# Conditioned transformer block with attention, Fourier mixing and a feed-forward part

A Trainium2 kernel in raw Bass, and a series of changes to it. Each change is traced through the code, then its result is given.

The sync engine streams weight tiles into the eight slots of `raw` in the fixed order `STREAM`. ScalarE writes a rounded high part into `wh`, VectorE writes the remainder into `wl`, and for each tile outside `MODS` PE sums three products (high by high, high by low, low by high) in PSUM. Between the splits VectorE accumulates further columns of `w_ada` with `mac`, and position tables such as `SQX`, `XTR` and `MOD_COLS` place normalisation, transposes, modulation and attention steps at chosen tiles. GpSimd computes the reciprocal norms. Counting semaphores such as `raw_full`, `wl_done`, `gemm_done`, `misc_full` and `misc_free` order the engines.

## The inputs

The reference program's inputs, by name, type and shape:

~~~text
x: float32 [1, 256, 2048]
c: float32 [1, 2048]
ctx: float32 [1, 256, 2048]
c_ctx: float32 [2048]
w_ada: float32 [1, 2048, 12288]
b_ada: float32 [1, 12288]
norm1_g: float32 [1, 2048]
w_in: float32 [1, 2048, 8192]
q_norm_g: float32 [1, 128]
k_norm_g: float32 [1, 128]
w_attn_o: float32 [1, 2048, 2048]
w_fourier: float32 [1, 1024, 2048]
w_out: float32 [1, 2048, 2048]
norm2_g: float32 [1, 2048]
w1: float32 [1, 2048, 8192]
w2: float32 [1, 8192, 2048]
final_norm_g: float32 [2048]
~~~

## The kernel

This version passes the check below. Parts that the changes do not touch are left out, as marked.

~~~python
from contextlib import ExitStack
import numpy as np
import concourse.bass as bass
from concourse import mybir
F32 = mybir.dt.float32
F32R = mybir.dt.float32r
ALU = mybir.AluOpType
ACT = mybir.ActivationFunctionType
AX = mybir.AxisListType
P = 128
D = 2048
T = 256
TB = T // P
KT = D // P
HD = 128
NH = 16
NKV = 4
QPK = NH // NKV
DFF = 4 * D
FW = 1024
FG = 256
NC = 1024
HC = 512
EPS = 1e-6
SCALE = HD ** -0.5
K0, V0, FO0, GA0, GF0 = 2048, 2560, 3072, 4096, 6144
RAW = 8
SPL = 4
AHEAD = 2
CHUNKS = [("K", 8), ("V", 8), ("F", 16), ("Q0", 16), ("Q1", 16), ("GA0", 16), ("GA1", 16),
          ("GF0", 16), ("GF1", 16), ("A0", 16), ("B0", 8), ("A1", 16), ("B1", 8), ("O0", 16), ("O1", 16)]
CI = {name: i for i, (name, _) in enumerate(CHUNKS)}
MODS = ["S0", "C0", "S1", "C1"]
MOD_BANKS = {"S0": (0, 1), "C0": (2, 3), "S1": (4, 7), "C1": (4, 7)}
K_AMONG = {("S1", 9): 1, ("S1", 15): 1}
# ... lines 36 to 42 left out
MODS_END = len(TILES)
for _name, _n in CHUNKS:
    TILES += [(_name, k) for k in range(_k if _name == "K" else 0, _n)]
LAST = {name: m for m, (name, _) in enumerate(TILES)}
FIRST = {name: TILES.index((name, 0)) for name in LAST}
# ... lines 48 to 50 left out
N2 = DFF // P * (D // NC)
CI1 = len(CHUNKS)
ADA_COLS = [6, 7, 8, 9, 4, 5, 10, 11]
STREAM = []
ADA_AT = {}
ADA_END = {}
_units, _n = 0.0, 0
for _m, (_name, _k) in enumerate(TILES):
    STREAM.append(("M", _m, 0))
    _units += 0.0 if _m < MODS_END else 2.0 if _name in "KV" else 1.0
    ADA_AT[_m] = []
    while _n < 128 and _n < _units * 0.6:
        ADA_AT[_m].append(_n)
        STREAM.append(("A", _n // KT, _n % KT))
        if _n % KT == KT - 1:
            ADA_END[_m] = _n // KT
        _n += 1
assert _n == 128
S1 = len(STREAM)
STREAM_AT = {("M", m): i for i, (kind, m, _) in enumerate(STREAM) if kind == "M"}
SQX = {8 + 2 * n: n for n in range(4)}
XN = {16 + n: n for n in range(4)}
TAB_K = 21
MOD_COLS = {LAST[name] + (2 if p < 3 else 1): p for p, name in enumerate(MODS)}
XTR = {22 + 2 * n: (("x", "c")[n % 2], n // 2) for n in range(16)}
FOUR1 = {FIRST["Q0"] + 1 + d: d for d in range(8)}
FOUR2 = {FIRST["Q0"] + 9 + g: g for g in range(4)}
KTR = {FIRST["V"] + 6 + t: t for t in range(4)}
ROPE_Q = {FIRST[f"Q{c}"] + 17 + g: (c, g) for c in range(2) for g in range(4)}
QTR = {FIRST[f"Q{c}"] + 19 + g: (c, g) for c in range(2) for g in range(4)}
UNITS = NH * TB
SLOT0 = FIRST["Q1"] + 8
SLOTS = {SLOT0 + 2 * u: u for u in range(UNITS + 3)}
OH = {SLOT0 + 2 * UNITS + 1 + g: g for g in range(4)}
OL = {SLOT0 + 2 * (UNITS + 2) + g: g for g in range(4)}
MTR = {FIRST["B0"] + 10 + g: (0, g) for g in range(4)} | {FIRST["O0"] + 1 + g: (1, g) for g in range(4)}
XS_NOW = 3
G1_LOAD, G2_LOAD, X_LOAD = FIRST["Q0"] + 24, FIRST["A0"] + 4, FIRST["A1"] + 20
ADA_SUM = {m + 1: jc for m, jc in ADA_END.items()}
ADA_SUM = {min(m, M1 - 1): jc for m, jc in ADA_SUM.items()}
MISC = [("vec", 0)]
# ... lines 92 to 123 left out
HI = [("f", g) for g in range(4)] + [("o", g) for g in range(4)]
HI += [("m", k) for k in MTR.values()] + [("xs", k) for k in range(KT)]
HI_AT = {key: i + 1 for i, key in enumerate(HI)}
def block_program(nc, x, c, ctx_, c_ctx, w_ada, b_ada, norm1_g, w_in, q_norm_g, k_norm_g,
                  w_attn_o, w_fourier, w_out, norm2_g, w1, w2, final_norm_g,
                  identity, dft, rope_c, rope_s, out):
    with ExitStack() as stack:
# ... lines 131 to 138 left out
        def place(name, shape, dt, region, skip=0):
            return nc.alloc_sbuf_tensor_at(name, shape, dt, offset=where[region] + skip)
        def little(name, shape, dt=F32):
            t = nc.alloc_sbuf_tensor_at(name, shape, dt, offset=small[0])
            n = 4
            for d in shape[1:]:
                n *= d
            small[0] += (n + 31) // 32 * 32
            return t
# ... lines 148 to 226 left out
        nb = little("nb", [P, UNITS])
        rsum = little("rsum", [P, UNITS])
        rinv = little("rinv", [P, UNITS])
        print(small[0], nc.sbuf_usable_end)
        assert small[0] <= nc.sbuf_usable_end, (small[0], nc.sbuf_usable_end)
        bank = [stack.enter_context(nc.psum_tensor(f"bank{i}", [P, HC], F32)) for i in range(8)]
        def sem(name):
            return stack.enter_context(nc.semaphore(name))
        vec_in = sem("vec_in")
        x_in = sem("x_in")
        ctx_in = sem("ctx_in")
        ident_in = sem("ident_in")
        dft_in = sem("dft_in")
        rope_in = sem("rope_in")
        raw_full = [sem(f"raw_full{i}") for i in range(RAW)]
        g1_in = sem("g1_in")
        g2_in = sem("g2_in")
        xr_in = sem("xr_in")
        fg_in = sem("fg_in")
        stored = sem("stored")
# ... lines 247 to 296 left out
        def misc_wait_full(eng, key):
            b, n = MISC_AT[key]
            eng.wait_ge(misc_full[b], n + 1)
            return bank[b]
        def misc_wait_freed(eng, key):
            b, n = MISC_AT[key]
            eng.wait_ge(misc_free[b], n + 1)
        def wait_bank(eng, ci, last, b):
            if b < 3:
                eng.wait_ge(bank_full, 3 * ci + b + 1)
            else:
                eng.wait_ge(gemm_done, last + 1)
        @block.sync
        def _(sp):
            def slot_free(s):
                if s < RAW:
                    return
                kind, a, k = STREAM[s - RAW]
                if kind == "M":
                    sp.wait_ge(wl_done, a + 1)
                else:
                    sp.wait_ge(mac_step, a * KT + k + 1)
            def tile_source(m):
                name, k = TILES[m]
                r = slice(k * P, (k + 1) * P)
                if name in MODS:
                    chunk = "SC".index(name[0]) * 2 + int(name[1])
                    return w_ada[r, chunk * NC:(chunk + 1) * NC]
                if name in "KV":
                    col = K0 if name == "K" else V0
                    return w_in[2 * k * P:2 * (k + 1) * P, col:col + HC].rearrange("(t p) n -> p t n", p=P)
                col0 = {"F": FO0, "Q0": 0, "Q1": NC, "GA0": GA0, "GA1": GA0 + NC, "GF0": GF0, "GF1": GF0 + NC}
                if name in col0:
                    return w_in[r, col0[name]:col0[name] + NC]
                n = int(name[1])
                return {"A": w_attn_o, "B": w_fourier, "O": w_out}[name[0]][r, n * NC:(n + 1) * NC]
            for s, (kind, a, k) in enumerate(STREAM):
                if kind == "M" and a == G1_LOAD:
                    b, n = MISC_AT["four2", 3]
                    sp.wait_ge(misc_full[b], n + 1)
                    sp.dma_start(g1row[:], b_ada[2 * D:3 * D].partition_broadcast(P)).then_inc(g1_in, 16)
                if kind == "M" and a == G2_LOAD:
                    sp.wait_ge(pv_done, UNITS)
                    sp.dma_start(g2row[:], b_ada[5 * D:6 * D].partition_broadcast(P)).then_inc(g2_in, 16)
                if kind == "M" and a == X_LOAD:
                    sp.wait_ge(gemm_done, LAST["A1"] + 1)
                    sp.dma_start(x1[:], x.rearrange("(b p) n -> p b n", p=P)).then_inc(xr_in, 16)
                slot_free(s)
                if kind == "M":
                    src = tile_source(a)
                else:
                    src = w_ada[k * P:(k + 1) * P, ADA_COLS[a] * NC:(ADA_COLS[a] + 1) * NC]
                dst = raw[:, s % RAW, :]
                if kind == "M" and TILES[a][0] in "KV":
                    dst = dst.rearrange("p (t n) -> p t n", t=2)
                sp.dma_start(dst, src).then_inc(raw_full[s % RAW], 16)
            def load_w1(i, k):
                s = S1 + k
                if isinstance(i, int) and i == 0 and k < RAW:
                    slot_free(s)
                else:
                    sp.wait_ge(wl_done, i * KT + (M1 + k - RAW + 1))
                sp.dma_start(raw[:, s % RAW, :], w1[k * P:(k + 1) * P, bass.ts(i, NC)])\
                    .then_inc(raw_full[s % RAW], 16)
# ... lines 361 to 365 left out
            with nc.sync.Fori(0, N2 // 8) as g:
                for j in range(8):
                    sp.wait_ge(wl_done, g * 8 + (M2 + j - RAW + 1))
                    sp.dma_start(raw[:, (S1 + j) % RAW, :],
                                 w2[bass.ds(g * 512 + (j // 2) * P, P), (j % 2) * NC:(j % 2 + 1) * NC])\
                        .then_inc(raw_full[(S1 + j) % RAW], 16)
            sp.wait_ge(x1_ready, 8)
            sp.dma_start(fgrow[:], final_norm_g.partition_broadcast(P)).then_inc(fg_in, 16)
            for b in range(TB):
                sp.wait_ge(res_ready, b + 1)
                sp.dma_start(out[b * P:(b + 1) * P, :], res[:, b, :]).then_inc(stored, 16)
            sp.wait_ge(stored, 16 * TB)
        @block.gpsimd
        def _(pool):
            nc.gpsimd.memset(ones[:], 1.0).then_inc(const_set, 1)
            nc.gpsimd.memset(cc4[:, 4 * KT:].bitcast(F32), 0.0).then_inc(const_set, 1)
            nc.gpsimd.memset(half_neg[:], -0.5).then_inc(const_set, 1)
            pool.wait_ge(const_set, 3)
            steps = [0]
            def then(ins):
                steps[0] += 1
                ins.then_inc(pool_step, 1)
                pool.wait_ge(pool_step, steps[0])
            def rstd(result, total, mean, width, n):
                then(nc.gpsimd.tensor_scalar(mean, total, 1.0 / width, EPS, ALU.mult, ALU.add))
                return nc.gpsimd.tensor_tensor(result, mean, half_neg[:, 0:n], ALU.pow)
            pool.wait_ge(sqx_ready, 4)
            rstd(rsx[:], ssx[:], msum[:, 0:4], D, 4).then_inc(rstd_ready, 1)
            pool.wait_ge(sqk_ready, 16)
            pool.wait_ge(rstd_ready, 1)
            rstd(rsk[:], ssk[:], msum[:], HD, 16).then_inc(rstd_ready, 1)
            for ch in range(2):
                pool.wait_ge(sqq_ready, 16 * (ch + 1))
                pool.wait_ge(rstd_ready, 2 + ch)
                then(rstd(rsq[:, ch, :], ssq[:, ch, :], msum[:], HD, 16))
                then(nc.gpsimd.tensor_scalar(qs[:, ch, :], rsq[:, ch, :], SCALE, None, ALU.mult))
                nc.gpsimd.tensor_scalar(nqs[:, ch, :], qs[:, ch, :], -1.0, None, ALU.mult).then_inc(rstd_ready, 1)
            for parts, result, seen, n in ((ss1, rs1, sq1_ready, 4), (ss2, rs2, sq2_ready, 5)):
                pool.wait_ge(seen, 8)
                pool.wait_ge(rstd_ready, n)
                then(nc.gpsimd.tensor_tensor(parts[:, :, 0:2], parts[:, :, 0:2], parts[:, :, 2:4], ALU.add))
                then(nc.gpsimd.tensor_tensor(msum2[:, 0:2], parts[:, :, 0], parts[:, :, 1], ALU.add))
                rstd(result[:], msum2[:, 0:2], msum2[:, 2:4], D, 2).then_inc(rstd_ready, 1)
        @block.scalar
        def _(act):
            act.dma_start(ident[:], identity).then_inc(ident_in, 16)
            for r in (0, 2):
                act.dma_start(pair_sum[r:r + 2, :], identity[0:2, 0:2]).then_inc(ident_in, 16)
            act.dma_start(rows[0:16, :], c.rearrange("(r n) -> r n", n=P)).then_inc(vec_in, 16)
            act.dma_start(rows[16:32, :], c_ctx.rearrange("(r n) -> r n", n=P)).then_inc(vec_in, 16)
            act.dma_start(rows[32:48, :], norm1_g.rearrange("(r n) -> r n", n=P)).then_inc(vec_in, 16)
            act.dma_start(rows[48:64, :], norm2_g.rearrange("(r n) -> r n", n=P)).then_inc(vec_in, 16)
            act.dma_start(rows[64:96, :], b_ada[0:2 * D].rearrange("(r n) -> r n", n=P)).then_inc(vec_in, 16)
            act.dma_start(rows[96:128, :], b_ada[3 * D:5 * D].rearrange("(r n) -> r n", n=P)).then_inc(vec_in, 16)
            act.dma_start(xt[:], x.rearrange("(b p) n -> p b n", p=P)).then_inc(x_in, 16)
            act.dma_start(ct[:], ctx_.rearrange("(b p) n -> p b n", p=P)).then_inc(ctx_in, 16)
            act.dma_start(ropeC[:], rope_c.rearrange("(b p) n -> p b n", p=P)).then_inc(rope_in, 16)
            act.dma_start(ropeS[:], rope_s.rearrange("(b p) n -> p b n", p=P)).then_inc(rope_in, 16)
            act.dma_start(gq[:, 0, :], q_norm_g.partition_broadcast(P)).then_inc(rope_in, 16)
            act.dma_start(gq[:, 1, :], k_norm_g.partition_broadcast(P)).then_inc(rope_in, 16)
            act.dma_start(dft_sb[:], dft.rearrange("(b p) n -> p b n", p=P)).then_inc(dft_in, 16)
            b0 = misc_wait_full(act, ("vec", 0))
            nc.scalar.activation(cols[:], b0[:, 0:P], ACT.Copy).then_inc(misc_free[MISC_AT["vec", 0][0]], 1)
            misc_wait_freed(act, ("vec", 0))
            nc.scalar.activation(th[:], cols[:, 0:2 * KT].rearrange("p (v k) -> p v k", v=2), ACT.Tanh, scale=0.5)\
                .then_inc(tanh_ready, 1)
            act.wait_ge(cc_ready, 1)
            nc.scalar.activation(cc4[:, 0:4 * KT].rearrange("p (k v) -> p k v", v=4)[:, :, 0:2], cc[:], ACT.Copy)\
                .then_inc(cc4_hi, 1)
            def split_hi(m_wait, slot_wait, s, m, n_raw):
                act.wait_ge(raw_full[s % RAW], n_raw)
                if slot_wait is not None:
                    act.wait_ge(gemm_done, slot_wait)
                nc.scalar.activation(wh[:, m % SPL, :], raw[:, s % RAW, :], ACT.Copy).then_inc(wh_done, 1)
            def modulate_hi(k):
                act.wait_ge(gain_ready, 1 if k < 4 else 2)
                for src, dst, vv in ((xhT, hT, 0), (chT, cT, 1)):
                    misc_wait_freed(act, (("x", "c")[vv], k))
                    for f in (2 * k, 2 * k + 1):
                        nc.scalar.activation(dst[0][:, f, :], src[:, f, :], ACT.Identity,
                                             bias=mods[:, 0, f, vv:vv + 1], scale=gain1[:, f, vv:vv + 1])\
                            .then_inc(h_hi, 1)
            def evacuate(name, func, dest, **kw):
                for b in range(4):
                    wait_bank(act, CI[name], LAST[name], b)
                    nc.scalar.activation(dest(b), bank[b][:], func, **kw).then_inc(bank_free, 1)
            def cut(t, col):
                return lambda b: t[:, b % 2, col + b // 2 * HC:col + (b // 2 + 1) * HC]
            def squares(src, junk, total, seen, n):
                for h in range(4):
                    if n + h:
                        act.wait_ge(seen, n + h)
                    nc.scalar.activation(junk(h), src(h), ACT.Square, accum_out=total(h)).then_inc(seen, 1)
            def post(m):
                name, k = TILES[m]
                if m in SQX:
                    n = SQX[m]
                    t, arrived = ((xt, x_in), (ct, ctx_in))[n // 2]
                    act.wait_ge(arrived, 16)
                    if n:
                        act.wait_ge(sqx_ready, n)
                    nc.scalar.activation(junk_x[:], t[:, n % 2, :], ACT.Square, accum_out=ssx[:, n:n + 1])\
                        .then_inc(sqx_ready, 1)
                if name in MODS and k == KT - 1:
                    p = MODS.index(name)
                    act.wait_ge(gemm_done, m + 1)
                    if p:
                        misc_wait_full(act, ("mod", p - 1))
                    for half in range(2):
                        nc.scalar.activation(modrow[:, half * HC:(half + 1) * HC], bank[MOD_BANKS[name][half]][0:4, :],
                                             ACT.Copy).then_inc(modrow_ready, 1)
                if m in XTR:
                    key = XTR[m]
                    b = misc_wait_full(act, key)
                    dst = {"x": xhT, "c": chT}[key[0]]
                    nc.scalar.activation(dst[:, 2 * key[1]:2 * key[1] + 2, :].rearrange("p f t -> p (f t)"), b[:],
                                         ACT.Copy).then_inc(misc_free[MISC_AT[key][0]], 1)
                if m == LAST["K"]:
                    misc_wait_freed(act, ("x", 7))
                    evacuate("K", ACT.Copy, lambda b: kraw[:, b, :])
                if 0 <= m - LAST["K"] - 1 < 4:
                    t = m - LAST["K"] - 1
                    if t == 0:
                        act.wait_ge(bank_free, 4 * CI["K"] + 4)
                        act.wait_ge(const_set, 3)
                    squares(lambda h: kraw[:, t, h * HD:(h + 1) * HD], lambda h: krot[:, t, h * HD:(h + 1) * HD],
                            lambda h: ssk[:, 4 * t + h:4 * t + h + 1],
                            sqk_ready, 4 * t)
                if m == LAST["V"]:
                    misc_wait_freed(act, ("c", 7))
                    evacuate("V", ACT.Copy, lambda b: v[:, b, :])
                if m in KTR:
# ... lines 498 to 584 left out
                                                 accum_out=ss1[:, b % 2, 2 * ch + b // 2:2 * ch + b // 2 + 1])\
                                .then_inc(sq1_ready, 1)
            def modulate2_hi(g):
                b = misc_wait_full(act, ("xs", g))
                for j in range(2):
                    f = 2 * g + j
                    nc.scalar.activation(h2T[0][:, f, :], b[:, j * T:(j + 1) * T], ACT.Identity,
                                         bias=mods2[:, 0, f:f + 1], scale=gain2[:, f:f + 1]).then_inc(hi_done, 1)
            for m, (name, k) in enumerate(TILES):
                if name == "K":
                    modulate_hi(k)
                s = STREAM_AT["M", m]
                split_hi(m, m - SPL + 1 if m >= SPL else None, s, m, 16 * (s // RAW + 1))
                if m >= AHEAD:
                    post(m - AHEAD)
            def hi_1(i, k):
                s = S1 + k
                split_hi(None, i * KT + (M1 + k - SPL + 1), s, k, i * (16 * KT // RAW) + 16 * (s // RAW + 1))
            def hidden(i, g):
                act.wait_ge(hT_full, i * 4 + (g + 1))
                nc.scalar.activation(hid[:, bass.ds(i * 8 + 2 * g, 2), :], bank[4 + g][:].rearrange("p (f t) -> p f t", f=2),
                                     ACT.Square).then_inc(hid_ready, 1)
            for k in range(KT):
                hi_1(0, k)
                if k < AHEAD:
                    post(M1 - AHEAD + k)
                if k == AHEAD - 1:
# ... lines 612 to 620 left out
            def hi_2(g, j):
                s = S1 + j
                if j % 4 == 0:
                    q = j // 4
                    if not (isinstance(g, int) and g == 0):
                        act.wait_ge(gemm_done, g * 8 + (M2 + j - 4))
                    nc.scalar.activation(hidS[0][:, q, :, :], hid[:, bass.ds(g * 4 + 2 * q, 2), :], ACT.Copy)\
                        .then_inc(hs_hi, 1)
                split_hi(None, g * 8 + (M2 + j - SPL + 1), s, j,
                         g * (16 * 8 // RAW) + 16 * ((s + (M2 - M1)) // RAW + 1))
# ... lines 631 to 646 left out
        def _(dve):
            steps = [0]
            def then(ins):
                steps[0] += 1
                ins.then_inc(dve_step, 1)
                dve.wait_ge(dve_step, steps[0])
            dve.wait_ge(tanh_ready, 1)
            then(nc.vector.tensor_scalar(th[:], th[:], 1.0, 0.5, ALU.add, ALU.mult))
            nc.vector.tensor_tensor(cc[:].rearrange("p k v -> p v k"), th[:],
                                    cols[:, 0:2 * KT].rearrange("p (v k) -> p v k", v=2), ALU.mult).then_inc(cc_ready, 1)
            dve.wait_ge(cc4_hi, 1)
            cc4_k = cc4[:, 0:4 * KT].rearrange("p (k v) -> p k v", v=4)
            nc.vector.tensor_tensor(cc4_k[:, :, 2:4], cc[:], cc4_k[:, :, 0:2].bitcast(F32), ALU.subtract)\
                .then_inc(cc4_ready, 1)
            def rope_tables(which):
                pair = gq[:, which, :].rearrange("p (j two) -> p j two", two=2)
                for t in range(TB):
                    then(nc.vector.tensor_tensor(tabC[:, t, :], ropeC[:, t, :], gq[:, which, :], ALU.mult))
                    s_in = ropeS[:, t, :].rearrange("p (j two) -> p j two", two=2)
                    s_out = tabS[:, t, :].rearrange("p (j two) -> p j two", two=2)
                    for e in range(2):
                        then(nc.vector.tensor_tensor(s_out[:, :, e], s_in[:, :, e], pair[:, :, 1 - e], ALU.mult))
            def mod_columns(p):
                half, kind = divmod(p, 2)
                b = misc_wait_full(dve, ("mod", p))
                f = slice(8 * half, 8 * half + 8)
                bias = cols[:, 64 + 16 * kind + 8 * half:72 + 16 * kind + 8 * half]
                mine = b[:, 0:16].rearrange("p (f v) -> p f v", v=2)
                for vv in range(2):
                    ins = nc.vector.tensor_tensor(mods[:, kind, f, vv], mine[:, :, vv], bias, ALU.add)
                    if vv == 0:
                        then(ins)
                ins.then_inc(misc_free[MISC_AT["mod", p][0]], 1)
                if kind == 1:
                    misc_wait_freed(dve, ("mod", p))
                    for vv in range(2):
                        g = cols[:, 32 + 8 * half:40 + 8 * half]
                        ins = nc.vector.scalar_tensor_tensor(gain1[:, f, vv], mods[:, 1, f, vv], 1.0, g, ALU.add, ALU.mult)
                        if vv == 0:
                            then(ins)
                    ins.then_inc(gain_ready, 1)
            def modulate_lo(k):
                for vv, (src, dst) in enumerate(((xhT, hT), (chT, cT))):
                    n = 2 * k + vv
                    misc_wait_freed(dve, (("x", "c")[vv], k))
                    dve.wait_ge(gain_ready, 1 if k < 4 else 2)
                    if n >= 2:
                        dve.wait_ge(h_lo, n - 1)
                    for j in range(2):
                        f = 2 * k + j
                        nc.vector.tensor_scalar(hmod[:, vv, j, :], src[:, f, :], gain1[:, f, vv:vv + 1],
                                                mods[:, 0, f, vv:vv + 1], ALU.mult, ALU.add).then_inc(h_tmp, 1)
                    dve.wait_ge(h_tmp, 2 * n + 2)
                    dve.wait_ge(h_hi, 2 * n + 2)
                    nc.vector.tensor_tensor(dst[1][:, 2 * k:2 * k + 2, :], hmod[:, vv, :, :],
                                            dst[0][:, 2 * k:2 * k + 2, :].bitcast(F32), ALU.subtract).then_inc(h_lo, 1)
            def split_lo(n_wh, s, m):
                dve.wait_ge(wh_done, n_wh)
                nc.vector.tensor_tensor(wl[:, m % SPL, :], raw[:, s % RAW, :], wh[:, m % SPL, :].bitcast(F32), ALU.subtract)\
                    .then_inc(wl_done, 1)
            def mac(j):
                jc, k = divmod(j, KT)
                s = STREAM.index(("A", jc, k))
                dve.wait_ge(raw_full[s % RAW], 16 * (s // RAW + 1))
                if k == 0:
                    if jc == 0:
                        dve.wait_ge(gemm_done, MODS_END)
                        misc_wait_full(dve, ("mod", 3))
                    if jc >= 2:
                        misc_wait_full(dve, ("ada", jc - 2, 0 if jc < 6 else 1))
                    nc.vector.tensor_scalar(acc[:, jc % 2, :], raw[:, s % RAW, :], cc[:, k, 0:1], None, ALU.mult)\
                        .then_inc(mac_step, 1)
                else:
                    dve.wait_ge(mac_step, j)
                    nc.vector.scalar_tensor_tensor(acc[:, jc % 2, :], raw[:, s % RAW, :], cc[:, k, 0:1], acc[:, jc % 2, :],
                                                   ALU.mult, ALU.add).then_inc(mac_step, 1)
            def rotate(src, dst, t, n):
                c_b = tabC[:, t, :].unsqueeze(1).to_broadcast([P, n, HD])
                s_b = tabS[:, t, :].rearrange("p (j two) -> p j two", two=2)
                s4 = src.rearrange("p (h j two) -> p h j two", h=n, two=2)
                d4 = dst.rearrange("p (h j two) -> p h j two", h=n, two=2)
                for e in range(2):
                    then(nc.vector.tensor_tensor(d4[:, :, :, e], s4[:, :, :, 1 - e],
                                                 s_b[:, :, e].unsqueeze(1).to_broadcast([P, n, HD // 2]), ALU.mult))
                s3 = src.rearrange("p (h d) -> p h d", h=n)
                then(nc.vector.tensor_tensor(s3, s3, c_b, ALU.mult))
                return nc.vector.tensor_tensor(dst, dst, src, ALU.add)
            def cut(t, col):
                return lambda b: t[:, b % 2, col + b // 2 * HC:col + (b // 2 + 1) * HC]
            def post(m):
                if m in XN:
                    n = XN[m]
                    dve.wait_ge(rstd_ready, 1)
                    t = (xt, ct)[n // 2]
                    nc.vector.tensor_scalar(t[:, n % 2, :], t[:, n % 2, :], rsx[:, n:n + 1], None, ALU.mult)\
                        .then_inc(xn_ready, 1)
                if m == TAB_K:
                    dve.wait_ge(rope_in, 64)
                    rope_tables(1)
                if m in MOD_COLS and MOD_COLS[m] < 3:
                    mod_columns(MOD_COLS[m])
                if m in ADA_SUM:
                    jc = ADA_SUM[m]
                    if jc < 4:
                        kind, half = divmod(jc, 2)
# ... lines 752 to 756 left out
                        if kind == 1:
                            misc_wait_freed(dve, ("ada", jc, 0))
                            nc.vector.scalar_tensor_tensor(gain2[:, f], mods2[:, 1, f], 1.0,
                                                           cols[:, 48 + 8 * half:56 + 8 * half], ALU.add, ALU.mult)\
                                .then_inc(g_done, 1)
                    else:
                        row, arrived = ((g1row, g1_in), (g2row, g2_in))[(jc - 4) // 2]
                        dve.wait_ge(arrived, 16)
                        for half in range(2):
                            b = misc_wait_full(dve, ("ada", jc, half))
# ... lines 767 to 770 left out
                if 0 <= t < 4:
# ... lines 772 to 779 left out
                    if t == 3:
                        dve.wait_ge(rstd_ready, 2)
                        for w in range(4):
                            w3 = krot[:, w, :].rearrange("p (h d) -> p h d", h=NKV)
                            nc.vector.tensor_tensor(w3, w3, rsk[:, 4 * w:4 * w + 4].unsqueeze(2).to_broadcast([P, NKV, HD]),
                                                    ALU.mult).then_inc(kn_ready, 1)
                        rope_tables(0)
                if m in FOUR2:
# ... lines 788 to 801 left out
                if m in SLOTS:
                    u = SLOTS[m]
                    if u < UNITS:
# ... lines 805 to 807 left out
                        then(nc.vector.tensor_reduce(mx[:, u:u + 1], bank[4][:], AX.X, ALU.max))
                        dve.wait_ge(rstd_ready, 3 + h // 8)
                        nc.vector.tensor_tensor(nb[:, u:u + 1], mx[:, u:u + 1], nqs[:, h // 8, col:col + 1], ALU.mult)\
                            .then_inc(nb_ready, 1)
# ... lines 812 to 823 left out
                for ch in range(2):
# ... lines 825 to 831 left out
                    if m == LAST[f"B{ch}"]:
# ... lines 833 to 837 left out
                        for b in range(4):
                            dve.wait_ge(bank_free, 4 * CI[f"B{ch}"] + b + 1)
                            part = cut(gateA, ch * NC)(b)
                            nc.vector.tensor_tensor(part, part, cut(gateF, ch * NC)(b), ALU.add).then_inc(mid_done, 1)
                    if m == LAST[f"O{ch}"]:
                        dve.wait_ge(xr_in, 16)
                        for b in range(4):
# ... lines 845 to 852 left out
                            part = cut(x1, ch * NC)(b)
                            nc.vector.tensor_tensor(part, part, scr[:, b, :], ALU.add).then_inc(x1_ready, 1)
                if m in MTR:
                    ch, g = MTR[m]
# ... lines 857 to 863 left out
            def modulate2_lo(g):
                b = misc_wait_full(dve, ("xs", g))
                dve.wait_ge(hi_done, HI_AT["xs", 2 * g + 1])
                if g >= 2:
                    misc_wait_freed(dve, ("xs", g - 2))
                for j in range(2):
                    f = 2 * g + j
                    then(nc.vector.tensor_scalar(hmod2[:, g % 2, j, :], b[:, j * T:(j + 1) * T], gain2[:, f:f + 1],
                                                 mods2[:, 0, f:f + 1], ALU.mult, ALU.add))
                nc.vector.tensor_tensor(h2T[1][:, 2 * g:2 * g + 2, :], hmod2[:, g % 2, :, :],
                                        h2T[0][:, 2 * g:2 * g + 2, :].bitcast(F32), ALU.subtract)\
                    .then_inc(misc_free[MISC_AT["xs", g][0]], 1)
            for m, (name, k) in enumerate(TILES):
                if name == "K":
                    if k == 4:
                        mod_columns(3)
                    modulate_lo(k)
                split_lo(m + 1, STREAM_AT["M", m], m)
                for j in ADA_AT[m]:
                    mac(j)
                if m >= AHEAD:
                    post(m - AHEAD)
            def lo_1(i, k):
                split_lo(i * KT + (M1 + k + 1), S1 + k, k)
            def relu(i):
                for b in range(4):
                    if b < 3:
                        dve.wait_ge(bank_full, i * 3 + (3 * CI1 + b + 1))
                    else:
                        dve.wait_ge(gemm_done, i * KT + (M1 + KT))
                    if b == 0:
                        if not (isinstance(i, int) and i == 0):
                            dve.wait_ge(hT_full, i * 4)
                    nc.vector.tensor_scalar(hs[:, b % 2, b // 2 * HC:(b // 2 + 1) * HC], bank[b][:], 0.0, None, ALU.max)\
                        .then_inc(bank_free, 1)
            for k in range(KT):
# ... lines 900 to 902 left out
                if k == AHEAD - 1:
                    dve.wait_ge(rstd_ready, 5)
                    for half in range(2):
                        for t in range(TB):
                            nc.vector.tensor_scalar(xs[:, t, half * NC:(half + 1) * NC], x1[:, t, half * NC:(half + 1) * NC],
                                                    rs1[:, t:t + 1], None, ALU.mult).then_inc(xs_ready, 1)
                    dve.wait_ge(g_done, 2)
                    for g in range(XS_NOW):
# ... lines 911 to 918 left out
            def lo_2(g, j):
                if j % 4 == 0:
                    q = j // 4
                    dve.wait_ge(hs_hi, g * 2 + (q + 1))
                    nc.vector.tensor_tensor(hidS[1][:, q, :, :], hid[:, bass.ds(g * 4 + 2 * q, 2), :],
                                            hidS[0][:, q, :, :].bitcast(F32), ALU.subtract).then_inc(hs_lo, 1)
                split_lo(g * 8 + (M2 + j + 1), S1 + j, j)
# ... lines 926 to 932 left out
            for b in range(8):
# ... lines 934 to 940 left out
                nc.vector.tensor_tensor(x1[:, t, col:col + HC], x1[:, t, col:col + HC], scr2[:, b, :], ALU.add)\
                    .then_inc(x2_ready, 1)
            dve.wait_ge(rstd_ready, 6)
            dve.wait_ge(fg_in, 16)
            for t in range(TB):
# ... lines 946 to 948 left out
        def _(pe):
            def misc_take(key):
                b, n = MISC_AT[key]
                if n:
                    pe.wait_ge(misc_free[b], n)
                return bank[b], misc_full[b]
            def products(b, terms, start, stop):
                for j, (a_hi, a_lo, w_hi, w_lo) in enumerate(terms):
                    first, last = start and j == 0, stop and j == len(terms) - 1
                    nc.tensor.matmul(bank[b][:], a_hi, w_hi, start=first, stop=False)
                    nc.tensor.matmul(bank[b][:], a_hi, w_lo, start=False, stop=False)
                    ins = nc.tensor.matmul(bank[b][:], a_lo, w_hi, start=False, stop=last)
                return ins
            def tile_products(a, k, slot, banks, start, stop, free=None):
                for n, b in enumerate(banks):
                    half, t = n // 2, n % 2
                    if free is not None:
                        pe.wait_ge(bank_free, free + n)
                    w = slice(half * HC, (half + 1) * HC)
                    cols_t = slice(t * P, (t + 1) * P)
                    ins = products(b, [(a[0][:, k, cols_t], a[1][:, k, cols_t], wh[:, slot, w], wl[:, slot, w])], start, stop)
                    if n == 3:
                        ins.then_inc(gemm_done, 1)
                    elif stop:
                        ins.then_inc(bank_full, 1)
            pe.wait_ge(ident_in, 48)
            pe.wait_ge(vec_in, 96)
            pe.wait_ge(const_set, 3)
            b, full = misc_take(("vec", 0))
            nc.tensor.transpose(b[:, 0:P], rows[:], ident[:]).then_inc(full, 1)
            pe.wait_ge(cc4_ready, 1)
            def token_transposes(key, src, f0):
                b, full = misc_take(key)
                for n in range(4):
                    f, t = f0 + n // 2, n % 2
                    ins = nc.tensor.transpose(b[:, n * P:(n + 1) * P], src[:, t, f * P:(f + 1) * P], ident[:])
                ins.then_inc(full, 1)
            def hook(m):
# ... lines 987 to 994 left out
                if m in XTR:
                    key = XTR[m]
                    pe.wait_ge(xn_ready, {"x": 2, "c": 4}[key[0]])
                    token_transposes(key, {"x": xt, "c": ct}[key[0]], 2 * key[1])
                if m in ADA_SUM:
# ... lines 1000 to 1019 left out
                if m in FOUR1:
                    d = FOUR1[m]
                    if d == 0:
                        pe.wait_ge(dft_in, 16)
                    b, full = misc_take(("four1", d))
                    for t in range(TB):
# ... lines 1026 to 1028 left out
                if m in FOUR2:
                    g = FOUR2[m]
                    if g == 0:
                        for d in range(8):
                            misc_wait_freed(pe, ("four1", d))
                    b, full = misc_take(("four2", g))
                    for o in range(2):
# ... lines 1036 to 1050 left out
                if m in SLOTS:
                    u = SLOTS[m]
                    if u == 0:
                        for t in range(4):
                            misc_wait_freed(pe, ("k", t))
                        pe.wait_ge(bank_free, 4 * CI["V"] + 4)
                        for bb in (6, 7):
                            pe.wait_ge(misc_free[bb], max(n + 1 for key, (x_, n) in MISC_AT.items()
                                                          if x_ == bb and MISC.index(key) < _busy_from))
                    if u < UNITS:
                        h, t = divmod(u, TB)
                        if h % 8 == 0 and t == 0:
                            for g in range(4):
                                misc_wait_freed(pe, ("q", (h // 8, g)))
                        if u:
                            pe.wait_ge(exp_done, u)
# ... lines 1067 to 1093 left out
            for m, (name, k) in enumerate(TILES):
                last = m == LAST[name]
                if name == "K":
                    pe.wait_ge(h_lo, 2 * (k + 1))
                pe.wait_ge(wl_done, m + 1)
                if name in MODS:
# ... lines 1100 to 1123 left out
                else:
# ... lines 1125 to 1127 left out
                    if name == "B0" and k == 0:
                        for g in range(4):
                            misc_wait_freed(pe, ("four2", g))
                    if name[0] == "O" and k % 2 == 0 and name == "O0":
                        misc_wait_freed(pe, ("m", divmod(k // 2, 4)))
                    tile_products(a, k, m % SPL, range(4), k == 0, last, 4 * CI[name] - 3 if k == 0 else None)
                hook(m)
            def xs_transposes(g):
                pe.wait_ge(xs_ready, 2 if g < 4 else 4)
                token_transposes(("xs", g), xs, 2 * g)
            for g in range(XS_NOW):
                xs_transposes(g)
            def first_product(i, k):
                pe.wait_ge(wl_done, i * KT + (M1 + k + 1))
                if isinstance(i, int) and i == 0 and k % 2 == 0:
                    misc_wait_freed(pe, ("xs", k // 2))
                tile_products(h2T, k, k % SPL, range(4), k == 0, k == KT - 1,
                              i * 4 + (4 * CI1 - 3) if k == 0 else None)
            def hidden_transposes(i, g):
                if g == 0:
                    pe.wait_ge(bank_free, i * 4 + 4 * (CI1 + 1))
                if isinstance(i, int) and i == 0:
                    if g in (1, 2, 3):
                        pe.wait_ge(misc_free[4 + g], _uses[4 + g])
                else:
                    pe.wait_ge(hid_ready, i * 4 + (g - 3))
                for n in range(4):
                    f, t = 2 * g + n // 2, n % 2
                    ins = nc.tensor.transpose(bank[4 + g][:, n * P:(n + 1) * P], hs[:, t, f * P:(f + 1) * P], ident[:])
                ins.then_inc(hT_full, 1)
# ... lines 1158 to 1172 left out
            def second_product(g, j, start, stop):
                if j % 4 == 0:
                    pe.wait_ge(hs_lo, g * 2 + (j // 4 + 1))
                pe.wait_ge(wl_done, g * 8 + (M2 + j + 1))
                n = j % 2
                if start and j == 0:
                    pe.wait_ge(bank_free, 4 * (CI1 + N1))
                if start and j == 1:
                    pe.wait_ge(hid_ready, 4 * N1)
                q, e = divmod(j // 2, 2)
                tile_products([hidS[0][:, q, :, :], hidS[1][:, q, :, :]], e, j % SPL, range(4 * n, 4 * n + 4),
                              start and j < 2, stop and j >= 6)
# ... lines 1185 to 1208 left out
INPUTS = ["x", "c", "ctx", "c_ctx", "w_ada", "b_ada", "norm1_g", "w_in", "q_norm_g", "k_norm_g", "w_attn_o",
          "w_fourier", "w_out", "norm2_g", "w1", "w2", "final_norm_g"]
def kernel(**inputs):
# ... lines 1212 to 1221 left out
    for name, a in arrays.items():
        args.append(nc.dram_tensor(name, a.shape, mybir.dt.from_np(a.dtype), kind="ExternalInput").ap())
    out = nc.dram_tensor("out_0", (T, D), F32, kind="ExternalOutput").ap()
# ... lines 1225 to 1228 left out
~~~

## The check

Each version is built for the chip and then run in the instruction-level simulator with its race detector on. The run must end, and the outputs must be finite and agree with the reference within bounds. A version can fail by a data race (a PSUM bank conflict among them), a semaphore race, a deadlock, NaN or inf, wrong values, a read of memory that it has not written, or a refusal by the build. The simulator fills memory that was never written with NaN and refuses most reads of bytes that still belong to an earlier tile.

## Change 1, to the kernel above

~~~diff
--- before.py
+++ after.py
@@ -342,6 +342,8 @@
                     sp.wait_ge(gemm_done, LAST["A1"] + 1)
                     sp.dma_start(x1[:], x.rearrange("(b p) n -> p b n", p=P)).then_inc(xr_in, 16)
                 slot_free(s)
+                if s == 3:
+                    sp.wait_ge(vec_in, 96)
                 if kind == "M":
                     src = tile_source(a)
                 else:
~~~

The change makes the sync engine wait for `vec_in` to reach 96 before it issues the load at stream position 3. Two things are to be checked: whether the six loads that raise `vec_in` can all complete without any tile from position 3 onward, and whether the order of loads into `raw` and the counts on `raw_full` stay those that the consumers expect.

ScalarE issues six loads into `rows`, each with `.then_inc(vec_in, 16)`, and 6 × 16 = 96. They follow only the three loads that raise `ident_in`, and they stand before ScalarE's first wait, `misc_wait_full(act, ("vec", 0))`. Their sources are DRAM inputs and their destination is not `raw`. All six therefore complete with only stream positions 0 to 2 issued, and `sp.wait_ge(vec_in, 96)` passes. The value 96 needs every engine of every one of the six loads, so it can be reached in one way only.

The wait stands between `slot_free(s)` and the choice of `src`, so the sync engine still issues position 3 after position 2 and before position 4. Its slot is still `raw[:, 3, :]` and its semaphore `raw_full[3]`, raised by 16. ScalarE's `split_hi` still expects `16 * (s // RAW + 1)`, which is 16 here. A wait takes nothing from a count, so PE's own `pe.wait_ge(vec_in, 96)` is met as well. Later positions are only delayed.

Verdict: it passes the check.

Result: the version passed the check.

## Change 2, to the kernel above

~~~diff
--- before.py
+++ after.py
@@ -73,6 +73,9 @@
 TAB_K = 21
 MOD_COLS = {LAST[name] + (2 if p < 3 else 1): p for p, name in enumerate(MODS)}
 XTR = {22 + 2 * n: (("x", "c")[n % 2], n // 2) for n in range(16)}
+K_TILES = dict(CHUNKS)["K"]
+K_AT = [TILES.index(("K", k)) for k in range(K_TILES)]
+MODULATE = {K_AT[0] - 4: 0, K_AT[1] - 4: 1, K_AT[1] + 1: 2, K_AT[1] + 4: 3} | {K_AT[k]: k for k in range(4, K_TILES)}
 FOUR1 = {FIRST["Q0"] + 1 + d: d for d in range(8)}
 FOUR2 = {FIRST["Q0"] + 9 + g: g for g in range(4)}
 KTR = {FIRST["V"] + 6 + t: t for t in range(4)}
@@ -391,6 +394,17 @@
                 return nc.gpsimd.tensor_tensor(result, mean, half_neg[:, 0:n], ALU.pow)
             pool.wait_ge(sqx_ready, 4)
             rstd(rsx[:], ssx[:], msum[:, 0:4], D, 4).then_inc(rstd_ready, 1)
+            for k in range(K_TILES):
+                for vv, src in enumerate((xhT, chT)):
+                    n = 2 * k + vv
+                    misc_wait_freed(pool, (("x", "c")[vv], k))
+                    pool.wait_ge(gain_ready, 1 if k < 4 else 2)
+                    if n >= 2:
+                        pool.wait_ge(h_lo, n - 1)
+                    for j in range(2):
+                        f = 2 * k + j
+                        nc.gpsimd.tensor_scalar(hmod[:, vv, j, :], src[:, f, :], gain1[:, f, vv:vv + 1],
+                                                mods[:, 0, f, vv:vv + 1], ALU.mult, ALU.add).then_inc(h_tmp, 1)
             pool.wait_ge(sqk_ready, 16)
             pool.wait_ge(rstd_ready, 1)
             rstd(rsk[:], ssk[:], msum[:], HD, 16).then_inc(rstd_ready, 1)
@@ -423,7 +437,6 @@
             act.dma_start(ropeS[:], rope_s.rearrange("(b p) n -> p b n", p=P)).then_inc(rope_in, 16)
             act.dma_start(gq[:, 0, :], q_norm_g.partition_broadcast(P)).then_inc(rope_in, 16)
             act.dma_start(gq[:, 1, :], k_norm_g.partition_broadcast(P)).then_inc(rope_in, 16)
-            act.dma_start(dft_sb[:], dft.rearrange("(b p) n -> p b n", p=P)).then_inc(dft_in, 16)
             b0 = misc_wait_full(act, ("vec", 0))
             nc.scalar.activation(cols[:], b0[:, 0:P], ACT.Copy).then_inc(misc_free[MISC_AT["vec", 0][0]], 1)
             misc_wait_freed(act, ("vec", 0))
@@ -480,6 +493,8 @@
                     dst = {"x": xhT, "c": chT}[key[0]]
                     nc.scalar.activation(dst[:, 2 * key[1]:2 * key[1] + 2, :].rearrange("p f t -> p (f t)"), b[:],
                                          ACT.Copy).then_inc(misc_free[MISC_AT[key][0]], 1)
+                if m == FIRST["V"]:
+                    act.dma_start(dft_sb[:], dft.rearrange("(b p) n -> p b n", p=P)).then_inc(dft_in, 16)
                 if m == LAST["K"]:
                     misc_wait_freed(act, ("x", 7))
                     evacuate("K", ACT.Copy, lambda b: kraw[:, b, :])
@@ -591,10 +606,10 @@
                     nc.scalar.activation(h2T[0][:, f, :], b[:, j * T:(j + 1) * T], ACT.Identity,
                                          bias=mods2[:, 0, f:f + 1], scale=gain2[:, f:f + 1]).then_inc(hi_done, 1)
             for m, (name, k) in enumerate(TILES):
-                if name == "K":
-                    modulate_hi(k)
                 s = STREAM_AT["M", m]
                 split_hi(m, m - SPL + 1 if m >= SPL else None, s, m, 16 * (s // RAW + 1))
+                if m in MODULATE:
+                    modulate_hi(MODULATE[m])
                 if m >= AHEAD:
                     post(m - AHEAD)
             def hi_1(i, k):
@@ -686,16 +701,8 @@
                             then(ins)
                     ins.then_inc(gain_ready, 1)
             def modulate_lo(k):
-                for vv, (src, dst) in enumerate(((xhT, hT), (chT, cT))):
+                for vv, dst in enumerate((hT, cT)):
                     n = 2 * k + vv
-                    misc_wait_freed(dve, (("x", "c")[vv], k))
-                    dve.wait_ge(gain_ready, 1 if k < 4 else 2)
-                    if n >= 2:
-                        dve.wait_ge(h_lo, n - 1)
-                    for j in range(2):
-                        f = 2 * k + j
-                        nc.vector.tensor_scalar(hmod[:, vv, j, :], src[:, f, :], gain1[:, f, vv:vv + 1],
-                                                mods[:, 0, f, vv:vv + 1], ALU.mult, ALU.add).then_inc(h_tmp, 1)
                     dve.wait_ge(h_tmp, 2 * n + 2)
                     dve.wait_ge(h_hi, 2 * n + 2)
                     nc.vector.tensor_tensor(dst[1][:, 2 * k:2 * k + 2, :], hmod[:, vv, :, :],
@@ -874,11 +881,11 @@
                                         h2T[0][:, 2 * g:2 * g + 2, :].bitcast(F32), ALU.subtract)\
                     .then_inc(misc_free[MISC_AT["xs", g][0]], 1)
             for m, (name, k) in enumerate(TILES):
-                if name == "K":
-                    if k == 4:
+                split_lo(m + 1, STREAM_AT["M", m], m)
+                if m in MODULATE:
+                    if MODULATE[m] == 4:
                         mod_columns(3)
-                    modulate_lo(k)
-                split_lo(m + 1, STREAM_AT["M", m], m)
+                    modulate_lo(MODULATE[m])
                 for j in ADA_AT[m]:
                     mac(j)
                 if m >= AHEAD:
~~~

The change moves the `hmod` computation from VectorE to GpSimd, places modulation after the weight split at positions set by `MODULATE`, and issues the `dft_sb` load at `FIRST["V"]`. Two things are to be checked: whether every wait in `modulate_hi` and `modulate_lo` can be met by work that precedes it at the new positions, and whether `h_tmp` and `h_lo` order GpSimd's writes of `hmod` against VectorE's reads.

`K_AMONG` puts K 0 and K 1 beside `S1` tiles 9 and 15, behind the 32 tiles of `S0` and `C0`; the `C1` tiles follow, then K 2 to K 7. `K_AT[0] - 4` is thus at least 37, and `MODULATE` takes k in order. ScalarE evacuates block `c` of k at loop step 26 + 4k, always before `modulate_hi(k)`. `gain_ready` becomes 1 in `mod_columns(1)` at step 35, and 2 in `mod_columns(3)`, right before `modulate_lo(4)`. `split_hi` precedes modulation and needs `gemm_done` only through tile m − 4, so PE's wait on `h_lo` closes no circle.

GpSimd alone writes `hmod`, adding two to `h_tmp` per step. The Trainium skill's "GPSIMD Engine Reference" says that each core finishes its share before the next instruction, and that completion needs all eight. So `2 * n + 2` covers both tiles of step n. Subtraction n − 2 makes `h_lo` n − 1, which GpSimd awaits before rewriting that half. The single `dft_sb` load issues at step `FIRST["V"] + 2`, ahead of PE's use at `FIRST["Q0"] + 1`.

Verdict: it passes the check.

Result: the version passed the check.

## Change 3, on top of change 2

~~~diff
--- before.py
+++ after.py
@@ -57,9 +57,9 @@
 _units, _n = 0.0, 0
 for _m, (_name, _k) in enumerate(TILES):
     STREAM.append(("M", _m, 0))
-    _units += 0.0 if _m < MODS_END else 2.0 if _name in "KV" else 1.0
+    _units += 0.0 if _m < MODS_END + 2 else 2.0 if _name in "KV" else 1.0
     ADA_AT[_m] = []
-    while _n < 128 and _n < _units * 0.6:
+    while _n < 128 and _n < _units * 0.62:
         ADA_AT[_m].append(_n)
         STREAM.append(("A", _n // KT, _n % KT))
         if _n % KT == KT - 1:
~~~

The change starts the `mac` units two tiles later and raises their rate from 0.6 to 0.62, which rebuilds `STREAM`, `ADA_AT` and `ADA_END`. Two things are to be checked: whether all 128 units are placed with each column sum keeping its own entry in `ADA_SUM`, and whether the new interleaving lets every load into `raw` and every `mac` wait be satisfied in program order.

`K_AMONG` takes two of the eight K tiles, so six follow `MODS_END`; the first two now add 0.0. The other four add 8 units, the V tiles 16, and the 192 tiles after them 192, which makes 216. Since 216 × 0.62 = 133.9 exceeds 127, `assert _n == 128` holds, and the last unit is placed at 205 units, eleven tiles before the end. Column sums end every 25 or 26 units, from unit 25 on, where a tile counts one unit. All eight therefore keep their own key in `ADA_SUM`.

One loop appends `("M", _m, 0)` and then the units of `ADA_AT[_m]`, and VectorE consumes in that order: `split_lo`, then `mac(j)`. `slot_free(s)` waits on position s − 8, which VectorE has passed earlier. `mac` derives its `raw_full` count from `STREAM.index`, so the counts follow the new order. `mac(0)` falls on K 4, after `mod_columns(3)` has already seen `("mod", 3)`. A sum `jc >= 2` starts 17 units after sum `jc - 2` ended, over 25 tiles later, while that sum's PE step comes one tile after its end.

Verdict: it passes the check.

Result: the version passed the check.

## Change 4, on top of change 3

~~~diff
--- before.py
+++ after.py
@@ -69,7 +69,6 @@
 S1 = len(STREAM)
 STREAM_AT = {("M", m): i for i, (kind, m, _) in enumerate(STREAM) if kind == "M"}
 SQX = {8 + 2 * n: n for n in range(4)}
-XN = {16 + n: n for n in range(4)}
 TAB_K = 21
 MOD_COLS = {LAST[name] + (2 if p < 3 else 1): p for p, name in enumerate(MODS)}
 XTR = {22 + 2 * n: (("x", "c")[n % 2], n // 2) for n in range(16)}
@@ -394,6 +393,10 @@
                 return nc.gpsimd.tensor_tensor(result, mean, half_neg[:, 0:n], ALU.pow)
             pool.wait_ge(sqx_ready, 4)
             rstd(rsx[:], ssx[:], msum[:, 0:4], D, 4).then_inc(rstd_ready, 1)
+            pool.wait_ge(rstd_ready, 1)
+            for n, t in enumerate([xt, xt, ct, ct]):
+                nc.gpsimd.tensor_scalar(t[:, n % 2, :], t[:, n % 2, :], rsx[:, n:n + 1], None, ALU.mult)\
+                    .then_inc(xn_ready, 1)
             for k in range(K_TILES):
                 for vv, src in enumerate((xhT, chT)):
                     n = 2 * k + vv
@@ -741,12 +744,6 @@
             def cut(t, col):
                 return lambda b: t[:, b % 2, col + b // 2 * HC:col + (b // 2 + 1) * HC]
             def post(m):
-                if m in XN:
-                    n = XN[m]
-                    dve.wait_ge(rstd_ready, 1)
-                    t = (xt, ct)[n // 2]
-                    nc.vector.tensor_scalar(t[:, n % 2, :], t[:, n % 2, :], rsx[:, n:n + 1], None, ALU.mult)\
-                        .then_inc(xn_ready, 1)
                 if m == TAB_K:
                     dve.wait_ge(rope_in, 64)
                     rope_tables(1)
~~~

The change moves the scaling of `xt` and `ct` by `rsx` from VectorE's `post` to GpSimd, ahead of its `hmod` loop, and drops `XN`. Two things are to be checked: whether `rstd_ready` at 1 guarantees that `rsx` is written and the earlier readers of `xt` and `ct` have finished, and whether `xn_ready` at 2 and 4 covers the rows that PE then transposes.

ScalarE's four `ACT.Square` activations read both row blocks of `xt` and `ct`, after `x_in` or `ctx_in` reaches 16, and each adds one to `sqx_ready`. GpSimd passes `pool.wait_ge(sqx_ready, 4)` before `rstd`, so both loads have landed and all four reads are over. `rstd` returns the `ALU.pow` instruction that writes `rsx`, and its `.then_inc(rstd_ready, 1)` gives the first count. `pool.wait_ge(rstd_ready, 1)` therefore waits for the finished `rsx` on every Q7 core.

The list `[xt, xt, ct, ct]` with `n % 2` scales `xt` block 0, `xt` block 1, `ct` block 0 and `ct` block 1, each adding one to `xn_ready`. Each core works through its instructions in order, so 2 covers both blocks of `xt` and 4 both of `ct`. VectorE's branch is removed, so each block is scaled once. PE waits `{"x": 2, "c": 4}[key[0]]` before `token_transposes`, whose `t = n % 2` reads both blocks. The scaling precedes GpSimd's `hmod` loop, which depends on these transposes, so no circle forms.

Verdict: it passes the check.

Result: the version passed the check.

## Change 5, on top of change 3

~~~diff
--- before.py
+++ after.py
@@ -68,11 +68,12 @@
 assert _n == 128
 S1 = len(STREAM)
 STREAM_AT = {("M", m): i for i, (kind, m, _) in enumerate(STREAM) if kind == "M"}
-SQX = {8 + 2 * n: n for n in range(4)}
-XN = {16 + n: n for n in range(4)}
-TAB_K = 21
+X_IN = {2 * n: n for n in range(4)}
+SQX = {9 + 2 * n: n for n in range(4)}
+XN = {18 + n: n for n in range(4)}
+TAB_K = 30
 MOD_COLS = {LAST[name] + (2 if p < 3 else 1): p for p, name in enumerate(MODS)}
-XTR = {22 + 2 * n: (("x", "c")[n % 2], n // 2) for n in range(16)}
+XTR = {23 + 2 * n: (("x", "c")[n % 2], n // 2) for n in range(16)}
 K_TILES = dict(CHUNKS)["K"]
 K_AT = [TILES.index(("K", k)) for k in range(K_TILES)]
 MODULATE = {K_AT[0] - 4: 0, K_AT[1] - 4: 1, K_AT[1] + 1: 2, K_AT[1] + 4: 3} | {K_AT[k]: k for k in range(4, K_TILES)}
@@ -345,6 +346,8 @@
                     sp.wait_ge(gemm_done, LAST["A1"] + 1)
                     sp.dma_start(x1[:], x.rearrange("(b p) n -> p b n", p=P)).then_inc(xr_in, 16)
                 slot_free(s)
+                if s == 3:
+                    sp.wait_ge(vec_in, 96)
                 if kind == "M":
                     src = tile_source(a)
                 else:
@@ -431,12 +434,6 @@
             act.dma_start(rows[48:64, :], norm2_g.rearrange("(r n) -> r n", n=P)).then_inc(vec_in, 16)
             act.dma_start(rows[64:96, :], b_ada[0:2 * D].rearrange("(r n) -> r n", n=P)).then_inc(vec_in, 16)
             act.dma_start(rows[96:128, :], b_ada[3 * D:5 * D].rearrange("(r n) -> r n", n=P)).then_inc(vec_in, 16)
-            act.dma_start(xt[:], x.rearrange("(b p) n -> p b n", p=P)).then_inc(x_in, 16)
-            act.dma_start(ct[:], ctx_.rearrange("(b p) n -> p b n", p=P)).then_inc(ctx_in, 16)
-            act.dma_start(ropeC[:], rope_c.rearrange("(b p) n -> p b n", p=P)).then_inc(rope_in, 16)
-            act.dma_start(ropeS[:], rope_s.rearrange("(b p) n -> p b n", p=P)).then_inc(rope_in, 16)
-            act.dma_start(gq[:, 0, :], q_norm_g.partition_broadcast(P)).then_inc(rope_in, 16)
-            act.dma_start(gq[:, 1, :], k_norm_g.partition_broadcast(P)).then_inc(rope_in, 16)
             b0 = misc_wait_full(act, ("vec", 0))
             nc.scalar.activation(cols[:], b0[:, 0:P], ACT.Copy).then_inc(misc_free[MISC_AT["vec", 0][0]], 1)
             misc_wait_freed(act, ("vec", 0))
@@ -471,10 +468,19 @@
                     nc.scalar.activation(junk(h), src(h), ACT.Square, accum_out=total(h)).then_inc(seen, 1)
             def post(m):
                 name, k = TILES[m]
+                if m in X_IN:
+                    n = X_IN[m]
+                    t, source, arrived = ((xt, x, x_in), (ct, ctx_, ctx_in))[n // 2]
+                    act.dma_start(t[:, n % 2, :], source[n % 2 * P:(n % 2 + 1) * P, :]).then_inc(arrived, 16)
+                if m == TAB_K - AHEAD:
+                    act.dma_start(ropeC[:], rope_c.rearrange("(b p) n -> p b n", p=P)).then_inc(rope_in, 16)
+                    act.dma_start(ropeS[:], rope_s.rearrange("(b p) n -> p b n", p=P)).then_inc(rope_in, 16)
+                    act.dma_start(gq[:, 0, :], q_norm_g.partition_broadcast(P)).then_inc(rope_in, 16)
+                    act.dma_start(gq[:, 1, :], k_norm_g.partition_broadcast(P)).then_inc(rope_in, 16)
                 if m in SQX:
                     n = SQX[m]
                     t, arrived = ((xt, x_in), (ct, ctx_in))[n // 2]
-                    act.wait_ge(arrived, 16)
+                    act.wait_ge(arrived, 16 * (n % 2 + 1))
                     if n:
                         act.wait_ge(sqx_ready, n)
                     nc.scalar.activation(junk_x[:], t[:, n % 2, :], ACT.Square, accum_out=ssx[:, n:n + 1])\
~~~

The change splits the `xt` and `ct` loads into row blocks issued from ScalarE's `post`, defers the rope loads, shifts the related positions, and holds stream position 3 on `vec_in`. Two things are to be checked: whether `rope_in` at 64 is reachable before `rope_tables` needs its inputs, and whether `x_in` or `ctx_in` at 16 means that the first block has landed in full.

`TAB_K - AHEAD` is 28, so ScalarE issues the four loads on `rope_in` in `post(28)`, at loop step 30. Each adds 16, and 4 × 16 = 64 needs every engine of all four. VectorE reaches `dve.wait_ge(rope_in, 64)` in `post(30)`, at step 32, before `rope_tables(1)`. The loads wait for nothing that comes later on VectorE, so this place holds.

`X_IN` sends `xt[:, 0, :]` in `post(0)` and `xt[:, 1, :]` in `post(2)`, both raising `x_in` by 16. The first key of `SQX` is 9, so both loads have been issued when ScalarE meets `act.wait_ge(arrived, 16 * (n % 2 + 1))`, which is 16 for n = 0. A block has 128 partitions and runs on 16 engines, each adding one. The Trainium skill's page "DMA: Bandwidth & Descriptors" says that two DMAs in flight on one semaphore fill the count together.

Eight completions of each load make 16 and pass the wait, and the square can then read rows of block 0 that have not landed. `ctx_in` repeats the fault at n = 2, which comes later.

Verdict: it fails with a semaphore race.

Result: the version failed with a semaphore race.

~~~text
SemaphoreRace: Activation (I-1380) waits for semaphore $101 x_in >= 16, which can be met by Activation (I-1349) (incremented it to 16) and also by Activation (I-1355) (incremented it to 32): on hardware the wait may pass after either.
~~~
